# A change to a kernel

A Trainium2 kernel in Tile. Each change is traced through the code before it is run; then its result is given, and at the end why.

## The inputs

From the reference program:

~~~python
D_MODEL = 1024
BATCH = 1
SEQ = 512
DEPTH = 1
RET_HEADS = 4
RET_DK = 128
RET_DV = 256
RET_CHUNK = 128
FOX_HEADS = 8
FOX_DH = 64
FOX_BLOCK = 128
PEER_HEADS = 8
PEER_NKEYS = 128
PEER_NEXP = PEER_NKEYS * PEER_NKEYS
PEER_DQ = 256
PEER_HALF = PEER_DQ // 2
PEER_TOPK = 16
PEER_TOK_BLOCK = 128
PLE_DIM = 256
LN_EPS = 1e-5
ROPE_BASE = 10000.0
ALPHA = (2.0 * DEPTH) ** 0.25
BETA = (8.0 * DEPTH) ** -0.25
RET_QK_W = RET_HEADS * RET_DK
RET_V_W = RET_HEADS * RET_DV
FOX_W = FOX_HEADS * FOX_DH
IN_SPLITS = (RET_QK_W, RET_QK_W, RET_V_W, RET_V_W, FOX_W, FOX_W, FOX_W, FOX_HEADS, D_MODEL, D_MODEL)
N_IN = sum(IN_SPLITS)
kernel_name = "hybrid_retention_fox_peer_deepnorm"
_drawn_inputs = setup_inputs
def setup_inputs(seed: int = 0) -> dict:
    key = jax.random.key(seed)
    ks = jax.random.split(key, 24)
    f32 = jnp.float32
    D = D_MODEL
    nrm = lambda k, shape, s: jax.random.normal(k, shape, f32) * s
    return {
        "x": nrm(ks[0], (BATCH, SEQ, D), 1.0),
        "p": nrm(ks[1], (DEPTH, BATCH, SEQ, PLE_DIM), 1.0),
        "ln_emb_g": 1.0 + nrm(ks[2], (D,), 0.02),
        "ln_emb_b": nrm(ks[3], (D,), 0.02),
        "w_in": nrm(ks[4], (DEPTH, D, N_IN), D ** -0.5),
        "b_forget": 2.0 + nrm(ks[5], (DEPTH, FOX_HEADS), 0.5),
        "b_branch_gate": nrm(ks[6], (DEPTH, 2, D), 0.02),
        "w_ret_o": nrm(ks[7], (DEPTH, RET_V_W, D), RET_V_W ** -0.5),
        "w_fox_o": nrm(ks[8], (DEPTH, FOX_W, D), FOX_W ** -0.5),
        "w_out": nrm(ks[9], (DEPTH, D, D), BETA * D ** -0.5),
        "ln1_g": 1.0 + nrm(ks[10], (DEPTH, D), 0.02),
        "ln1_b": nrm(ks[11], (DEPTH, D), 0.02),
        "w_peer_q": nrm(ks[12], (DEPTH, D, PEER_HEADS * PEER_DQ), D ** -0.5),
        "peer_sub_keys": nrm(ks[13], (DEPTH, PEER_HEADS, 2, PEER_NKEYS, PEER_HALF), PEER_HALF ** -0.5),
        "peer_u": nrm(ks[14], (DEPTH, PEER_NEXP, D), D ** -0.5),
        "peer_v": nrm(ks[15], (DEPTH, PEER_NEXP, D), BETA * PEER_HEADS ** -0.5),
        "w_ple_gate": nrm(ks[16], (DEPTH, D, D), D ** -0.5),
        "b_ple_gate": nrm(ks[17], (DEPTH, D), 0.02),
        "w_ple": nrm(ks[18], (DEPTH, PLE_DIM, D), BETA * PLE_DIM ** -0.5),
        "ln2_g": 1.0 + nrm(ks[19], (DEPTH, D), 0.02),
        "ln2_b": nrm(ks[20], (DEPTH, D), 0.02),
    }
def setup_inputs(seed=0):
    import zlib
    import numpy as np
    out = dict(_drawn_inputs(seed))
    spreads = {}
    factors = {'b_branch_gate': 28.975, 'b_ple_gate': 28.296, 'ln2_g': 8.045, 'ln2_b': 8.365}
    for name, (base, spread) in spreads.items():
        noise = np.random.default_rng([zlib.crc32(name.encode()), seed]).standard_normal(out[name].shape)
        drawn = base * np.exp(spread * noise) if base else spread * noise
        out[name] = __import__('jax').numpy.asarray(drawn.astype(out[name].dtype))
    for name, factor in factors.items():
        out[name] = (out[name] * factor).astype(out[name].dtype)
    return out
~~~

## The kernel

This version passes the check below. Parts that the changes do not touch are left out, as marked.

~~~python
import math
from contextlib import ExitStack
import numpy as np
import concourse.bass as bass
import concourse.tile as tile
from concourse import mybir
from concourse._compat import with_exitstack
F32 = mybir.dt.float32
F32R = mybir.dt.float32r
U32 = mybir.dt.uint32
AF = mybir.ActivationFunctionType
ALU = mybir.AluOpType
PSUM = bass.MemoryType.PSUM
DRAM = bass.MemoryType.DRAM
S, D, P = 512, 1024, 128
NT = S // P
EPS = 1e-5
ALPHA = 2.0 ** 0.25
HEADS, K, NK = 8, 16, 128
NC = 112
LG = 4
DECAY = [1.0 - 2.0 ** (-5.0 - h) for h in range(4)]
def constants():
# ... lines 24 to 41 left out
    c["iota"] = np.tile(np.arange(P, dtype=np.float32), (P, 1))
    return c
def packed(w):
    return w.reshape(-1, 2, P, w.shape[1] // 512, 512).transpose(3, 0, 2, 1, 4)
def bcast(ap, n):
    return bass.AP(tensor=ap.tensor, offset=ap.offset, ap=[[0, P], [1, n]])
# ... lines 48 to 50 left out
    def __init__(self, t0, nt=2):
        self.t0, self.nt = t0, nt
        self.N, self.end = nt * P, t0 + nt
        self.blocks = range(t0, t0 + nt)
FIRST, REST = Group(0), Group(2)
class Borrow:
    TAGS = {"keys": "lg", "qs": "lg", "w": "sm", "cand": "sm"}
    def __init__(self, lender, pool):
        self.lender, self.pool = lender, pool
    def tile(self, shape, dt, tag, name, bufs=None):
        if tag not in self.TAGS:
            return self.pool.tile(shape, dt, tag=tag, name=name, bufs=bufs)
        to = self.TAGS[tag]
        return self.lender.tile(shape, dt, tag=to, name=name, bufs=LG if to == "lg" else None)
class Feed:
    def __init__(self):
        self.items, self.due, self.rate, self.when = [], 0.0, 0.0, None
    def step(self):
        while self.items:
            it = self.items[0]
            if isinstance(it, tuple):
                self.items.pop(0)
                it[0](*it[1:])
                return
            try:
                next(it)
                return
            except StopIteration:
                self.items.remove(it)
    def __call__(self, n=None):
        self.due += self.rate if n is None else n
        while self.due >= 1 and self.items and (self.when is None or self.when()):
            self.due -= 1
            self.step()
        if not self.items:
            self.due = 0.0
    def drain(self):
        while self.items:
            self.step()
        self.when = None
def width(ap):
    n = 1
    for d in ap.shape[1:]:
        n *= d
    return n
class Clock:
    ROW, BYTES = 1.2, 1.28
    def __init__(self):
        self.pe = self.dve = self.dma = 0.0
        self.before, self.pace, self.due = None, None, 0.0
    def matmul(self, a, kw):
        n, full = width(a[0]), a[1].dtype == F32
        self.pe += max(0.23, 0.00178 * n) if full else max(0.115, 0.015 + 0.00044 * n)
    def transpose(self, a, kw):
        self.pe += 0.14
    def vector(self, a, kw, more=0.0):
        self.before()
        n = width(a[1]) if len(a) > 1 and hasattr(a[1], "shape") else width(a[0])
        self.dve = max(self.dve, self.pe) + 0.07 + more + 0.00105 * max(n, width(a[0]))
    def search(self, a, kw):
        self.vector(a, kw, 0.075)
    def dma_start(self, a, kw):
        self.dma = max(self.dma, self.pe - 10) + a[0].shape[0] * width(a[0]) * 4 / 403e3
    def free(self):
        return self.dve <= self.pe
    def row(self):
        if self.pace:
            if self.due > self.pe or self.dve > self.pe + 6 or self.dma > self.pe + 2:
                return False
            self.due = max(self.due, self.pe - 3 * self.pace) + self.pace
        dma = max(self.dma, self.pe - 10) + self.BYTES
        dve = max(self.dve, self.pe - 12, dma) + self.ROW
        if not self.pace and dve > self.pe:
            return False
        self.dma, self.dve = dma, dve
        return True
    def meet(self):
        self.pe = self.dve = max(self.pe, self.dve)
class Timed:
    def __init__(self, engine, count):
        self.engine, self.count = engine, count
    def __getattr__(self, name):
        f, count = getattr(self.engine, name), self.count(name)
        def call(*a, **kw):
            if count and a:
                count(a, kw)
            return f(*a, **kw)
        return call
class Core:
    def __init__(self, nc, clock):
        self.nc = nc
        self.tensor = Timed(nc.tensor, lambda n: getattr(clock, n, None))
        self.vector = Timed(nc.vector, lambda n: clock.search if n in ("max_index", "match_replace") else clock.vector)
        self.sync, self.scalar = (Timed(e, lambda n: getattr(clock, n, None)) for e in (nc.sync, nc.scalar))
    def __getattr__(self, name):
        return getattr(self.nc, name)
def setup(ctx, tc, I):
    k = Ctx()
    k.clock = Clock()
    nc = Core(tc.nc, k.clock)
    k.nc, k.tc, k.I = nc, tc, I
    k.cp = ctx.enter_context(tc.tile_pool(name="cp", bufs=1))
    k.fp = ctx.enter_context(tc.tile_pool(name="fp", bufs=1))
    k.dr = ctx.enter_context(tc.tile_pool(name="dr", bufs=1, space=DRAM))
    k.tp = None
    k.n = 0
    k.feed, k.side, k.slow, k.fill = Feed(), Feed(), Feed(), Feed()
    k.later = []
    def flush():
        while k.later:
            f, *a = k.later.pop(0)
            f(*a)
    def rows():
        while k.feed.items and k.clock.row():
            k.feed.step()
    def tick():
        due, k.later = k.later, []
        for f, *a in due:
            f(*a)
        k.side()
        k.slow()
        k.fill()
        rows()
    k.tick, k.flush, k.clock.before = tick, flush, rows
    def slot(shape, dt, tag, name):
        pool = k.cp if tag in ("S1", "S2", "S3") else k.q1
        return pool.tile(shape, dt, tag=tag, name=name)
    k.slot = slot
    def uniq(s):
        k.n += 1
        return f"{s}_{k.n}"
    k.uniq = uniq
    return k
def rstd(k, dst, var, n):
    nc = k.nc
    v = k.tp.tile([P, n], F32, tag=f"rs_v{n}", name=k.uniq("v"))
    a = k.tp.tile([P, n], F32, tag=f"rs_a{n}", name=k.uniq("a"))
    nc.vector.tensor_scalar(v, var, EPS, None, op0=ALU.add)
    nc.scalar.activation(a, v, AF.Sqrt)
    nc.vector.reciprocal(dst, a)
    nc.vector.tensor_tensor(a, v, dst, op=ALU.mult)
    nc.vector.tensor_tensor(a, a, dst, op=ALU.mult)
    nc.vector.tensor_scalar(a, a, -0.5, 1.5, op0=ALU.mult, op1=ALU.add)
    nc.vector.tensor_tensor(dst, dst, a, op=ALU.mult)
def ln_stats(k, st, i, src):
    k.nc.vector.bn_stats(st[:, i, :], src)
def ln_tile(k):
    return k.tp.tile([P, 2, 6], F32, tag="ln_st", bufs=4, name=k.uniq("st"))
def layer_norm(k, dst, src, g, b, st=None, share=True):
    nc = k.nc
    mv = k.tp.tile([P, 2], F32, tag="ln_mv", name=k.uniq("mv"))
    rs = k.tp.tile([P, 1], F32, tag="ln_rs", name=k.uniq("rs"))
    if st is None:
        st = ln_tile(k)
        for i in range(2):
            ln_stats(k, st, i, src[:, i * 512:(i + 1) * 512])
    nc.vector.bn_aggr(mv, st)
    rstd(k, rs, mv[:, 1:2], 1)
    for i in (1, 0):
        sl = slice(i * 512, (i + 1) * 512)
        x = src[i] if isinstance(src, list) else src[:, sl]
        nc.vector.scalar_tensor_tensor(dst[:, sl], x, mv[:, 0:1], g[:, sl], op0=ALU.subtract, op1=ALU.mult)
        if i and share:
            nc.scalar.activation(dst[:, sl], dst[:, sl], AF.Copy, scale=rs)
            nc.gpsimd.tensor_tensor(dst[:, sl], dst[:, sl], b[:, sl], op=ALU.add)
        else:
            nc.vector.scalar_tensor_tensor(dst[:, sl], dst[:, sl], rs, b[:, sl], op0=ALU.mult, op1=ALU.add)
def split(k, hi, lo, src):
    k.nc.scalar.activation(hi, src, AF.Copy)
    k.nc.vector.tensor_tensor(lo, src, hi.bitcast(F32), op=ALU.subtract)
def transpose_block(k, src, dst, t, nch):
    nc = k.nc
    sl = slice(t * P, (t + 1) * P)
    for c0 in range(0, nch, 4):
        ps = k.px.tile([P, 4, P], F32, tag="px", name=k.uniq("tr"))
        for c in range(4):
            nc.tensor.transpose(ps[:, c, :], src[:, (c0 + c) * P:(c0 + c + 1) * P], k.ident)
        if isinstance(dst, tuple):
            split(k, dst[0][:, c0:c0 + 4, sl], dst[1][:, c0:c0 + 4, sl], ps)
        else:
            nc.scalar.activation(dst[:, c0:c0 + 4, sl], ps, AF.Copy)
def load_raw(k, src, c2, g):
    raw = k.wp.tile([P, 2, 512], F32, tag="wraw", name=k.uniq("wr"))
    k.nc.sync.dma_start(raw, src[g, c2])
    return raw
def part(x, c):
    return x[c // 4][:, c % 4, :] if isinstance(x, list) else x[:, c, :]
def proj(k, G, kind, src, col, act, kc, evac):
    nc = k.nc
    ps = [k.pp.tile([P, 512], F32, tag="pj", name=k.uniq("pj")) for _ in range(2)]
    for c2 in range(kc // 2):
        raw = load_raw(k, src, c2, col)
        if isinstance(act, tuple):
            wh = k.ws.tile([P, 2, 512], F32R, tag="whi", name=k.uniq("wh"))
            wl = k.ws.tile([P, 2, 512], F32R, tag="wlo", name=k.uniq("wl"))
# ... lines 246 to 268 left out
def tokens_load(k, G):
    for t in G.blocks:
        k.nc.sync.dma_start(k.h0[:, t, :], k.I["x"][t * P:(t + 1) * P, :])
        if t == 0:
            k.nc.sync.dma_start(k.g0, bcast(k.I["ln_emb_g"], D))
            k.nc.sync.dma_start(k.b0, bcast(k.I["ln_emb_b"], D))
def tokens_norm(k, t):
    layer_norm(k, k.h0[:, t, :], k.h0[:, t, :], k.g0, k.b0)
def rotary_to(k, G, dst):
    nc, tp = k.nc, k.tp
    ts = slice(G.t0 * P, G.end * P)
    def f(q, n, ps):
        sh = [P, n, G.N]
        sw = tp.tile(sh, F32, tag="sw", name=k.uniq("sw"))
        cos, sin = (c[:, None, ts].to_broadcast(sh) for c in (k.cos, k.sin))
        d = dst[:, q:q + n, :]
        nc.scalar.activation(sw[64:128], ps[0:64], AF.Copy)
        nc.scalar.activation(sw[0:64], ps[64:128], AF.Copy)
        nc.vector.tensor_tensor(d, ps, cos, op=ALU.mult)
        def rest():
            nc.vector.tensor_tensor(sw, sw, sin, op=ALU.mult)
            nc.vector.tensor_tensor(d, d, sw, op=ALU.add)
        k.later.append((rest,))
    return f
def copy_to(k, dst, scale=1.0):
    def f(q, n, ps):
        k.nc.scalar.activation(dst[:, q:q + n, :], ps, AF.Copy, scale=scale)
    return f
def retention(k, G, rq, z):
# ... lines 298 to 301 left out
    mv = tp.tile([P, nu, 2], F32, tag="gn_mv", name=k.uniq("mv"))
    rs = tp.tile([P, nu], F32, tag="gn_rs", name=k.uniq("rs"))
    sms = {}
    def scores(h):
        sm = sms[h] = tp.tile([P, sum(span)], F32, tag="sm", name=k.uniq("sm"))
        for j in range(G.end):
            n, m0 = span[j], max(j, G.t0)
            ps = k.px.tile([P, 512], F32, tag="px", name=k.uniq("rs"))
            nc.tensor.matmul(ps[:, :n], k.rk(j)[:, h, :], rq[:, h, (m0 - G.t0) * P:], start=True, stop=True)
            for b in range(n // P):
                far, o = m0 - j + b, off[j] + b * P
                nc.vector.scalar_tensor_tensor(sm[:, o:o + P], ps[:, b * P:(b + 1) * P], DECAY[h] ** (far * P),
                                               k.decay[:, int(far > 0), h, :], op0=ALU.mult, op1=ALU.mult)
    def values(h):
        sm = sms.pop(h)
        for u, i in enumerate(G.blocks):
            if u % 2 == 0:
                ps = k.px.tile([P, 2, 256], F32, tag="px", name=k.uniq("ry"))
# ... lines 320 to 323 left out
            st = tp.tile([P, 6], F32, tag="gn_st", name=k.uniq("st"))
# ... lines 325 to 341 left out
def forget_gates(k):
    nc, I = k.nc, k.I
    k.wf = k.q1.tile([P, 8, 8], F32, name="wf")
    nc.sync.dma_start(k.wf, I["w_forget"].rearrange("(c p) n -> p c n", p=P))
    k.bfg = k.q1.tile([P, 8], F32, name="bfg")
    nc.sync.dma_start(k.bfg, bcast(I["b_forget"], 8))
    k.wfs = [k.q1.tile([P, 8, 8], F32R, name=f"wf{i}") for i in range(2)]
    split(k, *k.wfs, k.wf)
    k.lf = k.q1.tile([P, 4, 8], F32, name="lf")
    zero = k.q1.tile([72, S], F32, name="zero")
    nc.vector.memset(zero, 0.0)
    k.pick = k.q1.tile([72, 8], F32R, name="pick")
    k.cT = k.q1.tile([72, S], F32R, name="cT")
# ... lines 355 to 358 left out
def forget_sums(k, G, act):
    nc, tp = k.nc, k.tp
    n1 = G.end * P
    pf = k.px.tile([P, G.nt, 8], F32, tag="px", name=k.uniq("pf"))
# ... lines 363 to 371 left out
    sh = [P, G.nt, 8]
    xf = tp.tile(sh, F32, tag="xf", name=k.uniq("xf"))
    ef = tp.tile(sh, F32, tag="ef", name=k.uniq("ef"))
# ... lines 375 to 379 left out
    pc = k.px.tile([P, 512], F32, tag="px", name=k.uniq("pc"))
# ... lines 381 to 385 left out
    hi, lo = k.cT[0:8, :n1], k.cT[64:72, :n1]
    nc.scalar.activation(hi, pc[:8, :n1], AF.Copy, scale=-1.0)
    nc.vector.scalar_tensor_tensor(lo, pc[:8, :n1], -1.0, hi.bitcast(F32), op0=ALU.mult, op1=ALU.subtract)
def forgetting_attention(k, G, fq, yf):
# ... lines 390 to 392 left out
    def logits(n):
        h, u = units[n]
        i, hp, hs = G.t0 + u, h // 2, slice((h % 2) * 64, (h % 2) * 64 + 64)
        if u == 0:
            heads[h] = tp.tile([P, G.nt], F32, tag="sums", name=k.uniq("sums"))
        n0, n1 = i * P, (i + 1) * P
        ps = k.px.tile([P, 512], F32, tag="px", name=k.uniq("lg"))
# ... lines 400 to 406 left out
        mx = tp.tile([P, 1], F32, tag="mx", name=k.uniq("mx"))
        nc.vector.tensor_reduce(mx, ps[:, :n1], axis=mybir.AxisListType.X, op=ALU.max, negate=True)
        lg = tp.tile([P, 512], F32, tag="lg", bufs=LG, name=k.uniq("l"))
        nc.scalar.activation(lg[:, :n1], ps[:, :n1], AF.Exp, bias=mx, accum_out=heads[h][:, u:u + 1])
        lgs[n], pss[n] = lg, ps
    def transposed(n):
        i, lg = G.t0 + units[n][1], lgs[n]
        tr = pss.pop(n).rearrange("p (a b) -> p a b", b=P)
        for j in range(i + 1):
            nc.tensor.transpose(tr[:, j, :], lg[:, j * P:(j + 1) * P], k.ident)
        nc.scalar.activation(lg.rearrange("p (a b) -> p a b", b=P)[:, :i + 1, :], tr[:, :i + 1, :], AF.Copy)
    def values(n):
        h, u = units[n]
        i, pT = G.t0 + u, lgs.pop(n).rearrange("p (a b) -> p a b", b=P)
        if u == 0:
            k.py = k.px.tile([P, G.nt, 64], F32, tag="py", bufs=1, name=k.uniq("py"))
        for j in range(i + 1):
            nc.tensor.matmul(k.py[:, u, :], pT[:, j, :], k.fv(j)[:, h * 64:(h + 1) * 64], start=j == 0, stop=j == i)
        if u == G.nt - 1:
            ri = tp.tile([P, G.nt], F32, tag="ri", name=k.uniq("ri"))
            nc.vector.reciprocal(ri, heads.pop(h))
            nc.vector.tensor_tensor(yf[:, :, h * 64:(h + 1) * 64], k.py,
                                    ri[:, :, None].to_broadcast([P, G.nt, 64]), op=ALU.mult)
# ... lines 430 to 437 left out
def swish(k, G, z, act):
    nc = k.nc
    for g in range(2):
        def f(q, ps):
            s = k.tp.tile([P, 512], F32, tag="lg", bufs=LG, name=k.uniq("si"))
            nc.scalar.activation(s, ps, AF.Silu)
            x = z[:, q, g * 512:(g + 1) * 512]
            k.later.append((lambda: nc.vector.tensor_tensor(x, x, s, op=ALU.mult),))
        proj(k, G, "N", k.I["w_in"], 4 + g, act, 8, f)
def branch_gates(k, G, dsts, act):
    nc = k.nc
    for gi, dst in enumerate(dsts):
        for g in range(2):
            def f(q, n, ps):
                for i in range(n):
                    c = g * 4 + q + i
                    nc.scalar.activation(dst(c), ps[:, i, :], AF.Sigmoid, bias=k.bbg[:, gi, c:c + 1])
            proj(k, G, "T", k.I["w_in"], 9 + gi * 2 + g, act, 8, f)
def residual(k, G, g, sts):
    nc = k.nc
    def f(q, ps):
        x = k.h0[:, G.t0 + q, g * 512:(g + 1) * 512]
        nc.vector.scalar_tensor_tensor(x, x, ALPHA, ps, op0=ALU.mult, op1=ALU.add)
        ln_stats(k, sts[q], g, x)
    return f
def load_ln1(k):
    g1 = k.tp.tile([P, D], F32, tag="gb", name=k.uniq("g1"))
    b1 = k.tp.tile([P, D], F32, tag="gb", name=k.uniq("b1"))
    k.nc.sync.dma_start(g1, bcast(k.I["ln1_g"], D))
    k.nc.sync.dma_start(b1, bcast(k.I["ln1_b"], D))
    return g1, b1
def attention(k, G, act, rq):
    nc, I, slot, side = k.nc, k.I, k.slot, k.side
    w_in, nt, N, parts = I["w_in"], G.nt, G.N, isinstance(act, tuple)
# ... lines 472 to 481 left out
    side.items, side.rate = [retention(k, G, rq, z)], 1
# ... lines 483 to 485 left out
    def f(q, ps):
        nc.scalar.activation(fv[:, q, :], ps, AF.Copy)
# ... lines 488 to 491 left out
    side.items, side.rate = [forgetting_attention(k, G, fq, yf)], 18 / 23
# ... lines 493 to 508 left out
        def f1(q, n, ps):
            d = sgr[:, g * 4 + q:g * 4 + q + n, :]
            nc.vector.tensor_tensor(d, ps, d, op=ALU.mult)
# ... lines 512 to 516 left out
        def f2(q, n, ps):
            c = slice(g * 4 + q, g * 4 + q + n)
            gf = sgf[g][:, q:q + n, :]
            nc.vector.tensor_tensor(gf, ps, gf, op=ALU.mult)
            nc.vector.tensor_tensor(sgr[:, c, :], sgr[:, c, :], gf, op=ALU.add)
            if parts:
                split(k, mh[:, c, :], mls[g][:, q:q + n, :], sgr[:, c, :])
        proj(k, G, "T", I["w_fox_o"], g, yT, 4, f2)
    return (mh, mls) if parts else sgr
def keys_values(k, G, act, rk, rv):
    nc = k.nc
    proj(k, G, "T", k.I["w_in"], 1, act, 8, rotary_to(k, G, rk))
    for g in range(2):
        def f(q, ps):
            nc.scalar.activation(rv[:, q, g * 512:(g + 1) * 512], ps, AF.Copy)
        proj(k, G, "N", k.I["w_in"], 2 + g, act, 8, f)
def first_blocks(k, unsplit):
# ... lines 534 to 544 left out
    mask = k.tp.tile([P, P], F32, tag="sm", name="mask")
# ... lines 546 to 554 left out
    k.side.items = [(tokens_load, k, REST)] + [(tokens_norm, k, t) for t in REST.blocks]
# ... lines 556 to 563 left out
    k.side.items, k.side.rate = [(transpose_block, k, k.h0[:, t, :], act, t - 2, 8) for t in REST.blocks], 0.5
# ... lines 565 to 588 left out
def product_keys(k, G, rp, kp, act):
    nc, I, nt = k.nc, k.I, G.nt
    s16 = rp.tile([P, nt, HEADS, 2, K], F32, tag=f"s16{G.t0}", bufs=1, name=k.uniq("s16"))
    i16 = rp.tile([P, nt, HEADS, 2, K], U32, tag=f"i16{G.t0}", bufs=1, name=k.uniq("i16"))
    def best(sc, t, hc):
        h, c = divmod(hc, 2)
        s2 = kp.tile([P, NK], F32, tag="s2", name=k.uniq("s2"))
        v, x = s16[:, t, h, c, :], i16[:, t, h, c, :]
        nc.vector.max(v[:, 0:8], sc)
        nc.vector.max_index(x[:, 0:8], v[:, 0:8], sc)
        nc.vector.match_replace(s2, v[:, 0:8], sc, -3.0e38)
        nc.vector.max(v[:, 8:16], s2)
        nc.vector.max_index(x[:, 8:16], v[:, 8:16], s2)
    def turned(g, qn, keys):
        ps = k.px.tile([P, 4, P], F32, tag="px", name=k.uniq("qt"))
        for c in range(4):
            nc.tensor.transpose(ps[:, c, :], qn[:, c, :], k.ident)
        qs = kp.tile([P, 4, P], F32, tag="qs", name=k.uniq("qs"))
        nc.scalar.activation(qs, ps, AF.Copy)
        for q in (0, 2):
            k.later.append((scores, g, q, 2, qs[:, q:q + 2, :], keys))
    def scores(g, q, n, qs, keys):
        sp = k.px.tile([P, nt * n, NK], F32, tag="px", name=k.uniq("sp"))
        for t in range(nt):
            for i in range(n):
                nc.tensor.matmul(sp[:, t * n + i, :], qs[:, i, t * P:(t + 1) * P], keys[:, q + i, :],
                                 start=True, stop=True)
        sc = kp.tile([P, nt * n, NK], F32, tag="sc", name=k.uniq("sc"))
        nc.scalar.activation(sc, sp, AF.Copy)
        for t in range(nt):
            for i in range(n):
                k.later.append((best, sc[:, t * n + i, :], t, g * 4 + q + i))
    for g in range(4):
        keys = kp.tile([P, 4, NK], F32, tag="keys", name=k.uniq("keys"))
        nc.sync.dma_start(keys.rearrange("p a b -> p (a b)"), I["keysT"][:, g * 512:(g + 1) * 512])
        def f(q, n, ps):
            qs = kp.tile([P, n, G.N], F32, tag="qs", name=k.uniq("qs"))
            nc.scalar.activation(qs, ps, AF.Copy)
            k.later.append((scores, g, q, n, qs, keys))
        def by_token(t, ps):
            qn = kp.tile([P, 4, P], F32, tag="qs", name=k.uniq("qn"))
            nc.scalar.activation(qn, ps, AF.Copy)
            k.later.append((turned, g, qn, keys))
        proj(k, G, "T" if nt > 1 else "N", I["w_peer_q"], g, act, 8, f if nt > 1 else by_token)
    if nt > 1:
        k.flush()
    return s16, i16
def embeddings(k):
    nc, I = k.nc, k.I
    k.pw = k.dr.tile([NT, P, D], F32, name="pw")
    pT, *w_ple = [k.slot([P, 2, 512], F32, tag, f"pw{tag}") for tag in ("H2", "H3", "H4")]
    def products(g, t):
        if t == 0:
            if g == 0:
                nc.sync.dma_start(pT, I["pT"].rearrange("(a p) n -> p a n", p=P))
            nc.sync.dma_start(w_ple[g], I["w_ple"][g, 0])
        ps = k.px.tile([P, 512], F32, tag="px", name=k.uniq("pw"))
        for a in range(2):
            nc.tensor.matmul(ps, pT[:, a, t * P:(t + 1) * P], w_ple[g][:, a, :], start=a == 0, stop=a == 1)
        w = k.tp.tile([P, 512], F32, tag="lg", bufs=LG, name=k.uniq("w"))
        nc.scalar.activation(w, ps, AF.Copy)
        nc.sync.dma_start(k.pw[t, :, g * 512:(g + 1) * 512], w)
# ... lines 651 to 653 left out
def embedding_gate(k, G, act, where, gs=(0, 1), scale=True):
    nc, I, h1 = k.nc, k.I, k.h0
    def tile(shape, what):
        if isinstance(where, dict):
            return k.slot(shape, F32, where[what], k.uniq(what))
        return where.tile(shape, F32, tag=what, bufs=1, name=k.uniq(what))
# ... lines 660 to 666 left out
        def add(x, d, w):
            nc.vector.tensor_tensor(d, w, d, op=ALU.mult)
            if scale:
                nc.vector.scalar_tensor_tensor(x, x, ALPHA, d, op0=ALU.mult, op1=ALU.add)
            else:
                nc.vector.tensor_tensor(x, x, d, op=ALU.add)
        def gate(t, ps):
            d = sg[:, t, :]
            nc.vector.tensor_tensor(d, ps, bple, op=ALU.add)
            nc.scalar.activation(d, d, AF.Sigmoid)
            k.later.append((add, h1[:, G.t0 + t, sl], d, pw[:, t, :]))
        proj(k, G, "N", I["w_ple_gate"], g, act, 8, gate)
    k.flush()
def select(k, rp, s16, i16, ki, kj, gate):
    nc = k.nc
    H = HEADS
    iff = rp.tile([P, H, 2, K], F32, tag="iff", bufs=1, name=k.uniq("iff"))
    nc.vector.tensor_copy(iff, i16)
    cand = rp.tile([P, H, NC], F32, tag="cand", bufs=1, name=k.uniq("cand"))
    for a0, a1, nb, o in ((0, 4, 16, 0), (4, 16, 4, 64)):
        sh = [P, H, a1 - a0, nb]
        nc.vector.tensor_tensor(cand[:, :, o:o + (a1 - a0) * nb].rearrange("p h (a b) -> p h a b", b=nb),
                                s16[:, :, 0, a0:a1][:, :, :, None].to_broadcast(sh),
                                s16[:, :, 1, 0:nb][:, :, None, :].to_broadcast(sh), op=ALU.add)
    yield
    pos = rp.tile([P, H, K], U32, tag="pos", bufs=1, name=k.uniq("pos"))
    tops = rp.tile([P, H, K], F32, tag="tops", bufs=1, name=k.uniq("tops"))
    for h in range(H):
        c2 = rp.tile([P, NC], F32, tag="c2", name=k.uniq("c2"))
        ts = tops[:, h, :]
        nc.vector.max(ts[:, 0:8], cand[:, h, :])
        nc.vector.max_index(pos[:, h, 0:8], ts[:, 0:8], cand[:, h, :])
        nc.vector.match_replace(c2, ts[:, 0:8], cand[:, h, :], -3.0e38)
        nc.vector.max(ts[:, 8:16], c2)
        nc.vector.max_index(pos[:, h, 8:16], ts[:, 8:16], c2)
        yield
    def u(tag, dt=U32):
        return rp.tile([P, H, K], dt, tag=tag, bufs=1, name=k.uniq(tag))
    al, ah, ra, rb, p12 = u("al"), u("ah"), u("ra"), u("rb"), u("p12")
    d = u("dd", F32)
    nc.vector.tensor_scalar(al, pos, 4, None, op0=ALU.logical_shift_right)
    nc.vector.tensor_scalar(ah, pos, 2, None, op0=ALU.logical_shift_right)
    nc.vector.scalar_tensor_tensor(d, ah, -12.0, al, op0=ALU.add, op1=ALU.subtract)
    nc.vector.scalar_tensor_tensor(d, pos, 64.0, d, op0=ALU.is_ge, op1=ALU.mult)
    nc.vector.tensor_tensor(ra, al, d, op=ALU.add)
    nc.vector.tensor_scalar(rb, pos, 15, None, op0=ALU.bitwise_and)
    nc.vector.tensor_scalar(p12, pos, 12, None, op0=ALU.bitwise_and)
    nc.vector.scalar_tensor_tensor(d, pos, 64.0, p12, op0=ALU.is_ge, op1=ALU.mult)
    nc.vector.tensor_tensor(rb, rb, d, op=ALU.subtract)
    yield
    for c, rank, dst in ((0, ra, ki), (1, rb, kj)):
        w = rp.tile([P, H, K, 8], F32, tag="w", bufs=1, name=k.uniq("w"))
        tab = iff[:, :, c, :]
        for n in (8, 4, 2, 1):
            m = rp.tile([P, H, K], U32, tag="m", name=k.uniq("m"))
            nc.vector.tensor_scalar(m, rank, n, None, op0=ALU.bitwise_and)
            sh = [P, H, K, n]
            mb = m[:, :, :, None].to_broadcast(sh)
            if n == 8:
                nc.scalar.activation(w, tab[:, :, None, 0:8].to_broadcast(sh), AF.Copy)
                nc.vector.copy_predicated(w, mb, tab[:, :, None, 8:16].to_broadcast(sh))
            else:
                nc.vector.copy_predicated(w[:, :, :, 0:n], mb, w[:, :, :, n:2 * n])
            yield
        nc.vector.tensor_copy(dst.rearrange("p (h c) -> p h c", c=K), w[:, :, :, 0])
    g4 = gate.rearrange("p (h c) -> p h c", c=K)
    nc.vector.tensor_tensor(g4, tops, tops[:, :, 0:1].to_broadcast([P, H, K]), op=ALU.subtract)
    nc.scalar.activation(gate, gate, AF.Exp)
    sm = rp.tile([P, H], F32, tag="gsm", name=k.uniq("gsm"))
    nc.vector.tensor_reduce(sm, g4, axis=mybir.AxisListType.X, op=ALU.add)
    nc.vector.reciprocal(sm, sm)
    nc.vector.tensor_tensor(g4, g4, sm[:, :, None].to_broadcast([P, H, K]), op=ALU.mult)
SG = 32
def by_slot(k, sp, routed):
    nc = k.nc
    ps = k.px.tile([P, 3, P], F32, tag="px", name=k.uniq("gt"))
    for i, src in enumerate(routed):
        nc.tensor.transpose(ps[:, i, :], src, k.ident)
    tr = sp.tile([P, 3, P], F32, tag="tr", bufs=1, name=k.uniq("gtr"))
    nc.scalar.activation(tr, ps, AF.Copy)
    return tr
def spread(k, sp, tr, n0, gd):
    nc = k.nc
    sh = [P, 8, P]
    iota = k.iota[:, None, :].to_broadcast(sh)
    def hot(u):
        a, b, c = sp.tile(sh, F32, tag="oa", name=k.uniq("oa")), k.obs[:, u % 2], u * 8
        for x, i in ((a, 0), (b, 1)):
            nc.vector.tensor_tensor(x, iota, tr[:, i, c:c + 8][:, :, None].to_broadcast(sh), op=ALU.is_equal)
        return a, b
    ahead = hot(0)
    for s in range(P // SG):
        for q in range(SG // 8):
            u = s * SG // 8 + q
            c = u * 8
            (a, b), ahead = ahead, hot(u + 1) if c + 8 < P else None
            if q == 0:
                stg = sp.tile([P, P, SG], F32, tag="stg", name=k.uniq("stg"))
            for m0 in (0, 4):
                gp = k.pp.tile([P, 4, P], F32, tag="pj", name=k.uniq("gp"))
                for m in range(4):
                    n = m0 + m
                    nc.scalar.activation(a[:, n, :], a[:, n, :], AF.Copy, scale=tr[:, 2, c + n:c + n + 1])
                    nc.tensor.matmul(gp[:, m, :], b[:, n, :], a[:, n, :], start=True, stop=True)
                n = q * 8 + m0
                nc.scalar.activation(stg[:, :, n:n + 4], gp.rearrange("p n i -> p i n"), AF.Copy)
                yield
        nc.scalar.dma_start(gd[:, :, n0 // SG + s], stg.rearrange("p (a i) n -> p a (i n)", i=4))
ROWS = 8
XTRA = 2
RES = 4
class Experts:
    def __init__(self, k, dense, gd, lead, ap, ph):
        self.k, self.gd, self.lead, self.ap, self.ph = k, gd, lead, ap, ph
        self.nd, self.ND = len(dense), len(dense) * P
        self.act, self.vw, self.gw, self.vraw = {}, {}, {}, {}
    def up(self, b, ps=None):
        k, nc, ND = self.k, self.k.nc, self.ND
        if b % 2 == 0:
            self.uraw = k.us.tile([P, 2, 8, P], F32, tag="uraw", name=k.uniq("ur"))
            nc.sync.dma_start(self.uraw, k.I["uT"][b // 2])
        if ps is None:
            ps = self.ph.tile([P, ND], F32, tag="hid", name=k.uniq("hid"))
        for c in range(8):
            nc.tensor.matmul(ps, self.uraw[:, b % 2, c, :], k.h1[:, c, :], start=c == 0, stop=c == 7)
        a = self.ap.tile([P, ND], F32, tag="a", bufs=self.lead + RES + XTRA, name=k.uniq("a"))
        nc.scalar.activation(a, ps, AF.Gelu)
        self.act[b] = a
    def fetch(self, b, dv):
        v = dv.tile([P, 2, D], F32, tag="vraw", name=self.k.uniq("vr"))
        self.k.nc.sync.dma_start(v, self.k.I["vP"][b // 2])
        self.vraw[b], self.vraw[b + 1] = v[:, 0], v[:, 1]
    def load(self, b, dp, dv):
        k, nc = self.k, self.k.nc
        if b not in self.vraw:
            self.fetch(b, dv)
        hi = dp.tile([P, D], F32R, tag="vhi", bufs=3, name=k.uniq("vh"))
        lo = dp.tile([P, D], F32R, tag="vlo", bufs=3, name=k.uniq("vl"))
        nc.scalar.activation(hi, self.vraw[b], AF.Copy)
        self.vw[b] = (hi, lo, self.vraw[b])
    def gate(self, b, dp):
        k, nc, ND = self.k, self.k.nc, self.ND
        if b % 4 == 0:
            g = dp.tile([P, ND // SG, 4, SG], F32, tag="gw", name=k.uniq("gw"))
# ... lines 811 to 817 left out
        ah = dp.tile([P, ND], F32R, tag="ah", bufs=4, name=k.uniq("ah"))
        al = dp.tile([P, ND], F32R, tag="al", bufs=3, name=k.uniq("al"))
        nc.scalar.activation(ah, a, AF.Copy)
        self.act[b] = (ah, al, a)
    def remainder(self, hi, lo, raw):
        self.k.nc.vector.tensor_tensor(lo, raw, hi.bitcast(F32), op=ALU.subtract)
    def down(self, b, acc, ms):
        nc = self.k.nc
        (ah, al, _), (vh, vl, _) = self.act[b], self.vw[b]
        for m in ms:
            sl = slice(m * P, (m + 1) * P)
            for g in range(2):
                vs = slice(g * 512, (g + 1) * 512)
                nc.tensor.matmul(acc[m][g], ah[:, sl], vh[:, vs], start=b == 0, stop=False, skip_group_check=True)
                nc.tensor.matmul(acc[m][g], ah[:, sl], vl[:, vs], start=False, stop=False, skip_group_check=True)
                nc.tensor.matmul(acc[m][g], al[:, sl], vh[:, vs], start=False, stop=b == NK - 1, skip_group_check=True)
class Gather:
    def __init__(self, k, pool, t, bufs):
        self.k, self.t = k, t
        self.x = pool.tile([P, D], F32, tag="xg", bufs=bufs, name=k.uniq("xg"))
        self.gate = pool.tile([P, HEADS * K], F32, tag="ggate", bufs=bufs, name=k.uniq("gg"))
        self.e = pool.tile([P, HEADS * K], U32, tag="geu", bufs=bufs, name=k.uniq("geu"))
        self.hid = pool.tile([P, HEADS * K], F32, tag="ghid", bufs=bufs, name=k.uniq("ghid"))
        k.nc.scalar.activation(self.x, k.h0[:, t, :], AF.Copy)
    def route(self, rp, s16, i16):
        k = self.k
        ki, kj = (rp.tile([P, HEADS * K], F32, tag=f"gk{i}", bufs=1, name=k.uniq("gk")) for i in range(2))
        yield from select(k, rp, s16, i16, ki, kj, self.gate)
        k.nc.vector.scalar_tensor_tensor(self.e, ki, float(NK), kj, op0=ALU.mult, op1=ALU.add)
        yield
    def rows(self):
        self.k.feed.items += [(self.up, c) for c in range(P)] + [(self.act,)] + [(self.down, c) for c in range(P)]
    def fetch(self, src, c):
        k = self.k
        pool, tag, n = k.rows[k.nrow % len(k.rows)]
        k.nrow += 1
        r = pool.tile([P, D], F32, tag=tag, bufs=n, name=k.uniq("row"))
        k.tc.nc.gpsimd.indirect_dma_start(out=r, out_offset=None, in_=src,
                                       in_offset=bass.IndirectOffsetOnAxis(ap=self.e[:, c:c + 1], axis=0))
        return r
    def up(self, c):
        r = self.fetch(self.k.I["peer_u"], c)
        self.k.tc.nc.vector.scalar_tensor_tensor(r, r, 1.0, self.x, op0=ALU.mult, op1=ALU.mult,
                                              accum_out=self.hid[:, c:c + 1])
    def act(self):
        nc = self.k.tc.nc
        nc.scalar.activation(self.hid, self.hid, AF.Gelu)
        nc.vector.tensor_tensor(self.hid, self.hid, self.gate, op=ALU.mult)
    def down(self, c):
        r, h1 = self.fetch(self.k.I["peer_v"], c), self.k.h0[:, self.t, :]
        self.k.tc.nc.vector.scalar_tensor_tensor(h1, r, self.hid[:, c:c + 1], h1, op0=ALU.mult, op1=ALU.add)
def channel(k, dense, lead, ctx):
    nc, tc, I = k.nc, k.tc, k.I
    gd = k.dr.tile([P, NK // 4, len(dense) * P // SG, 4 * SG], F32, name="gd")
    ap = ctx.enter_context(tc.tile_pool(name="ap", bufs=2))
    k.us = ctx.enter_context(tc.tile_pool(name="us", bufs=2))
    ph = ctx.enter_context(tc.tile_pool(name="ph", bufs=2, space=PSUM))
    ex = Experts(k, dense, gd, lead, ap, ph)
    k.fill.items, k.fill.rate = [(ex.up, b) for b in range(lead)], 8
    k.fill.when = lambda: len(k.fill.items) > RES and k.clock.dve > k.clock.pe + 2
    k.clock.pace, k.clock.due = 4.2, k.clock.pe
    c0 = ExitStack()
    with ExitStack() as c1:
        k.pp = c1.enter_context(tc.tile_pool(name="pp2", bufs=4, space=PSUM))
        k.px = c1.enter_context(tc.tile_pool(name="px2", bufs=2, space=PSUM))
        rp = c0.enter_context(tc.tile_pool(name="rp", bufs=2, side="right"))
        routed = [[rp.tile([P, HEADS * K], F32, bufs=1, name=f"rt{n}_{i}") for i in range(3)] for n in range(2)]
        with ExitStack() as c2:
            k.wp = c2.enter_context(tc.tile_pool(name="wp2", bufs=3))
            kp = c2.enter_context(tc.tile_pool(name="kp", bufs=2))
            s16, i16 = product_keys(k, REST, rp, kp, k.h1)
            k.side.items, k.side.rate = [select(k, rp, s16[:, 0], i16[:, 0], *routed[0])], 2.25
            embedding_gate(k, REST, k.h1, kp)
            k.side.drain()
        with ExitStack() as c2:
            sp = c2.enter_context(tc.tile_pool(name="sp", bufs=2))
            k.obs = k.slot([P, 2, 8, P], F32, "S2", "ob")
            k.iota = sp.tile([P, P], F32, tag="iota", bufs=1, name="iota")
            nc.sync.dma_start(k.iota, I["iota"])
            k.side.items, k.side.rate = [select(k, rp, s16[:, 1], i16[:, 1], *routed[1])], 0.65
            for n in range(len(dense)):
                k.fill()
                tr = by_slot(k, sp, routed[n])
                if n == len(dense) - 1:
                    c0.close()
                    dv = ctx.enter_context(tc.tile_pool(name="dv", bufs=2, side="right"))
                    for b in (0, 2):
                        ex.fetch(b, dv)
                for _ in spread(k, sp, tr, n * P, gd):
                    k.tick()
                k.side.drain()
            k.fill.drain()
    k.clock.before = lambda: None
    dp = ctx.enter_context(tc.tile_pool(name="dp", bufs=2))
    po = ctx.enter_context(tc.tile_pool(name="po", bufs=1, space=PSUM))
    acc = [[po.tile([P, 512], F32, name=f"acc{m}_{g}") for g in range(2)] for m in range(len(dense))]
    k.tp = dp
    near, far = (k.gp, "row", ROWS), (dp, "row2", 1)
    k.rows = [near] * ROWS + [far]
    gb = k.slot([P, 2, D], F32, "S2", "gb2")
    g2, b2 = gb[:, 0, :], gb[:, 1, :]
    def finish(t):
        layer_norm(k, k.h0[:, t, :], k.h0[:, t, :], g2, b2, share=False)
        nc.sync.dma_start(I["out"][t * P:(t + 1) * P, :], k.h0[:, t, :])
    for t in FIRST.blocks:
        k.feed.items.insert(max(0, len(k.feed.items) - (2 * P + 1) * (FIRST.end - 1 - t)), (finish, t))
    pace = len(k.feed.items) / (NK - 6)
    for b in range(2):
        ex.load(b, dp, dv)
    for i in range(RES):
        ex.up(lead + i, acc[i // 2][i % 2][:, :ex.ND])
    for b in range(2):
        ex.remainder(*ex.vw[b])
    k.feed(6)
    for b in range(3):
        ex.gate(b, dp)
    nc.sync.dma_start(g2, bcast(I["ln2_g"], D))
    nc.sync.dma_start(b2, bcast(I["ln2_b"], D))
# ... lines 936 to 938 left out
    for b in range(NK):
        if b + 2 < NK:
            ex.load(b + 2, dp, dv)
        while done < NK and done < lead + RES + (NK - lead - RES) * (b + 1) / (NK - 6):
            ex.up(done)
            done += 1
        if b + 3 < NK:
            ex.gate(b + 3, dp)
        k.feed(pace / 2)
        if b + 2 < NK:
            ex.remainder(*ex.vw[b + 2])
        k.feed(pace / 2)
        if b + 2 < NK:
            ex.remainder(*ex.act[b + 2])
        if b < NK - 2:
            ex.down(b, acc, range(len(dense)))
        if b == 0:
            for m, t in enumerate(dense):
                for g in range(2):
                    nc.vector.tensor_tensor(acc[m][g], acc[m][g], k.h0[:, t, g * 512:(g + 1) * 512], op=ALU.add)
    assert not k.feed.items
    for m, t in enumerate(dense):
        for b in (NK - 2, NK - 1):
            ex.down(b, acc, (m,))
        st = ln_tile(k)
        for g in range(2):
            ln_stats(k, st, g, acc[m][g])
        layer_norm(k, k.h0[:, t, :], acc[m], g2, b2, st=st, share=m < len(dense) - 1)
        for g in range(2):
            sl = slice(g * 512, (g + 1) * 512)
            nc.sync.dma_start(I["out"][t * P:(t + 1) * P, sl], k.h0[:, t, sl])
@with_exitstack
def decoder_layer(ctx, tc, I, lead):
    k = setup(ctx, tc, I)
    k.ident = k.cp.tile([P, P], F32, name="ident")
    tc.nc.sync.dma_start(k.ident, I["ident"])
    k.h0 = k.slot([P, NT, D], F32, "S1", "h0")
    with ExitStack() as c1:
        k.wp = c1.enter_context(tc.tile_pool(name="wp", bufs=3))
        k.pp = c1.enter_context(tc.tile_pool(name="pp", bufs=4, space=PSUM))
        k.px = c1.enter_context(tc.tile_pool(name="px", bufs=3, space=PSUM))
        k.q1 = q1 = c1.enter_context(tc.tile_pool(name="q1", bufs=1))
        k.tp = c1.enter_context(tc.tile_pool(name="tp", bufs=2))
        k.g0 = k.tp.tile([P, D], F32, tag="gb", name="g0")
        k.b0 = k.tp.tile([P, D], F32, tag="gb", name="b0")
        trig = q1.tile([P, 2, S], F32, name="trig")
        k.cos, k.sin = trig[:, 0, :], trig[:, 1, :]
        k.decay = q1.tile([P, 2, 4, P], F32, name="decay")
        k.tri = q1.tile([P, P], F32, name="tri")
        k.ones = q1.tile([P, 1], F32, name="ones")
        tc.nc.vector.memset(k.ones, 1.0)
        k.cmask = q1.tile([P, P], F32R, name="cmask")
        k.identr = q1.tile([P, P], F32R, name="identr")
        k.bbg = q1.tile([P, 2, 8], F32, name="bbg")
        c2 = ExitStack()
        k.ws = c2.enter_context(tc.tile_pool(name="ws", bufs=2, side="right"))
        act, rq = first_blocks(k, c2.close)
        k.gp = ctx.enter_context(tc.tile_pool(name="gp", bufs=1, side="right"))
        k.rows, k.nrow = [(k.gp, "row", ROWS)], 0
        rp = Borrow(k.tp, c2.enter_context(tc.tile_pool(name="rp0", bufs=2, side="right")))
        h1 = k.slot([P, 8, FIRST.N], F32, "S2", "h1f0")
        in_order = {mybir.EngineType.DVE, mybir.EngineType.Pool, mybir.EngineType.PE}
        ctx.enter_context(tc.manual_schedule(engines=in_order))
        k.clock.meet()
        for u, t in enumerate(FIRST.blocks):
            transpose_block(k, k.h0[:, t, :], h1, u, 8)
            g = Gather(k, k.fp, t, FIRST.nt)
            s16, i16 = product_keys(k, Group(t, 1), rp, rp, h1[:, :, u * P:(u + 1) * P])
            feed = k.slow if u else k.side
            feed.items = [(int,)] * 9 + [g.route(rp, s16[:, 0], i16[:, 0]), (g.rows,)]
            feed.rate = 0 if u else 3
        x = k.h0[:, 0:2, 512:]
        tc.nc.scalar.activation(x, x, AF.Copy, scale=ALPHA)
        embedding_gate(k, FIRST, h1, {"pw": "H5", "bple": "H6", "sg": "S3"}, (0,))
        rk, rv = k.slot([P, 4, REST.N], F32, "H2", "rk"), k.slot([P, REST.nt, D], F32, "S5", "rv")
        rk0, rv0 = k.rk, k.rv
        k.rk = lambda j: rk[:, :, (j - 2) * P:(j - 1) * P] if j > 1 else rk0(j)
        k.rv = lambda j: rv[:, j - 2, :] if j > 1 else rv0(j)
        keys_values(k, REST, act, rk, rv)
        k.side.drain()
        last_blocks(k, act, rq, h1)
        k.slow.drain()
        c2.close()
    channel(k, list(REST.blocks), lead, ctx)
def kernel(**inputs):
    import concourse.bacc as _bacc
    from concourse.bass_utils import run_bass_kernel_spmd as _run
    a = {n: np.asarray(v) for n, v in inputs.items()}
    arrays = {n: a[n][0] for n in ("x", "b_forget", "b_branch_gate", "ln1_g", "ln1_b", "b_ple_gate",
                                   "ln2_g", "ln2_b", "peer_u", "peer_v")}
# ... lines 1029 to 1037 left out
    arrays.update(constants())
    arrays = {f"in_{n}": np.ascontiguousarray(v) for n, v in arrays.items()}
    nc = _bacc.Bacc("TRN2", target_bir_lowering=False, num_devices=1)
    aps = {n[3:]: nc.dram_tensor(n, list(v.shape), mybir.dt.from_np(v.dtype), kind="ExternalInput").ap()
           for n, v in arrays.items()}
    aps["out"] = nc.dram_tensor("out_0", [S, D], F32, kind="ExternalOutput").ap()
    with tile.TileContext(nc, schedule_with_timeline_sim=True) as tc:
        decoder_layer(tc, aps, 46)
    r = _run(nc, [arrays], core_ids=[0])
    return r.results[0]["out_0"].reshape(1, S, D)
~~~

## The check

Each version is built for the chip and then run in the instruction-level simulator with its race detector on. The run must end, and the outputs must be finite and agree with the reference within bounds. A version can fail by a data race, a semaphore race, a deadlock, NaN or inf, wrong values, a read of memory that it has not written, or a refusal by the build. The simulator fills memory that was never written with NaN and refuses most reads of bytes that still belong to an earlier tile. Tile gives a tile its slot at its first write; tiles of one tag take their slots in the order in which the code first writes them, while other ready work may be reordered; a deadlock over slots is found when the kernel is built. The race detector takes semaphore waits and drains, with what follows from them, as order. Queue order serves between TensorE's matmuls and transposes, except in the row-tile case below; on another engine it does not order a compute instruction's write after an earlier compute instruction's read, whatever the distance. It also counts as data races, when nothing orders them, two engines on one PSUM bank and 32-partition quadrant, reads included; two matmuls from different row tiles of one tiling mode into one bank and quadrant; and two Pool instructions in which different Q7 cores both read or both write the same 16 partitions, the cores being counted from each operand's start partition. A wait on an engine's compute instruction covers its earlier compute instructions. Most reads of SBUF or PSUM bytes last written under another tensor's name are refused, padding included.

## Change 1, to the kernel above

~~~diff
--- before.py
+++ after.py
@@ -94,7 +94,7 @@
         n *= d
     return n
 class Clock:
-    ROW, BYTES = 1.2, 1.28
+    ROW, BYTES = 1.2, 1.36
     def __init__(self):
         self.pe = self.dve = self.dma = 0.0
         self.before, self.pace, self.due = None, None, 0.0
@@ -110,18 +110,16 @@
     def search(self, a, kw):
         self.vector(a, kw, 0.075)
     def dma_start(self, a, kw):
-        self.dma = max(self.dma, self.pe - 10) + a[0].shape[0] * width(a[0]) * 4 / 403e3
+        self.dma = max(self.dma, self.pe - 10) + a[0].shape[0] * width(a[0]) * 4 / 385e3
     def free(self):
         return self.dve <= self.pe
     def row(self):
-        if self.pace:
-            if self.due > self.pe or self.dve > self.pe + 6 or self.dma > self.pe + 2:
+        dma = max(self.dma, self.pe - 10) + self.BYTES
+        dve = max(self.dve, self.pe - 12, dma) + self.ROW
+        if dve > self.pe:
+            if not self.pace or self.due > self.pe or dve > self.pe + 6:
                 return False
             self.due = max(self.due, self.pe - 3 * self.pace) + self.pace
-        dma = max(self.dma, self.pe - 10) + self.BYTES
-        dve = max(self.dve, self.pe - 12, dma) + self.ROW
-        if not self.pace and dve > self.pe:
-            return False
         self.dma, self.dve = dma, dve
         return True
     def meet(self):
@@ -151,6 +149,7 @@
     k.nc, k.tc, k.I = nc, tc, I
     k.cp = ctx.enter_context(tc.tile_pool(name="cp", bufs=1))
     k.fp = ctx.enter_context(tc.tile_pool(name="fp", bufs=1))
+    k.wp = ctx.enter_context(tc.tile_pool(name="wp", bufs=3))
     k.dr = ctx.enter_context(tc.tile_pool(name="dr", bufs=1, space=DRAM))
     k.tp = None
     k.n = 0
@@ -800,7 +799,7 @@
         k, nc = self.k, self.k.nc
         if b not in self.vraw:
             self.fetch(b, dv)
-        hi = dp.tile([P, D], F32R, tag="vhi", bufs=3, name=k.uniq("vh"))
+        hi = k.wp.tile([P, D], F32R, tag="wraw", name=k.uniq("vh"))
         lo = dp.tile([P, D], F32R, tag="vlo", bufs=3, name=k.uniq("vl"))
         nc.scalar.activation(hi, self.vraw[b], AF.Copy)
         self.vw[b] = (hi, lo, self.vraw[b])
@@ -883,7 +882,6 @@
         rp = c0.enter_context(tc.tile_pool(name="rp", bufs=2, side="right"))
         routed = [[rp.tile([P, HEADS * K], F32, bufs=1, name=f"rt{n}_{i}") for i in range(3)] for n in range(2)]
         with ExitStack() as c2:
-            k.wp = c2.enter_context(tc.tile_pool(name="wp2", bufs=3))
             kp = c2.enter_context(tc.tile_pool(name="kp", bufs=2))
             s16, i16 = product_keys(k, REST, rp, kp, k.h1)
             k.side.items, k.side.rate = [select(k, rp, s16[:, 0], i16[:, 0], *routed[0])], 2.25
@@ -906,7 +904,9 @@
                 for _ in spread(k, sp, tr, n * P, gd):
                     k.tick()
                 k.side.drain()
-            k.fill.drain()
+            while k.fill.items:
+                k.fill.step()
+                k.clock.before()
     k.clock.before = lambda: None
     dp = ctx.enter_context(tc.tile_pool(name="dp", bufs=2))
     po = ctx.enter_context(tc.tile_pool(name="po", bufs=1, space=PSUM))
@@ -974,7 +974,6 @@
     tc.nc.sync.dma_start(k.ident, I["ident"])
     k.h0 = k.slot([P, NT, D], F32, "S1", "h0")
     with ExitStack() as c1:
-        k.wp = c1.enter_context(tc.tile_pool(name="wp", bufs=3))
         k.pp = c1.enter_context(tc.tile_pool(name="pp", bufs=4, space=PSUM))
         k.px = c1.enter_context(tc.tile_pool(name="px", bufs=3, space=PSUM))
         k.q1 = q1 = c1.enter_context(tc.tile_pool(name="q1", bufs=1))
~~~

### Trace

**Step 1. The diff, hunk by hunk.**
- `Clock.BYTES` goes from 1.28 to 1.36: trace-time pacing only.
- `dma_start` divisor goes from 403e3 to 385e3, and `row()` is rewritten: they decide when `k.feed.step()` is called while tracing.
- `setup` opens `k.wp` (name "wp", bufs=3) on `ctx`, after `cp` and `fp`. Its tag `wraw` is [P,2,512] F32, 4 KiB × 3.
- `Experts.load`: `hi` [P,1024] F32R moves from `dp` tag `vhi` (3 slots) to `k.wp` tag `wraw` (3 slots).
- `channel`: pool "wp2", which lived only in the first `c2`, is removed.
- `k.fill.drain()` becomes a loop of `k.fill.step()` and `k.clock.before()`.
- `decoder_layer`: pool "wp" on `c1` is removed.

**Step 2. Pacing.** Can the new `row()` change the order within the feed? `rows()` still calls `k.feed.step()`, which takes `items[0]`. The list holds 128 `up`, `act`, 128 `down` per block, so only the placement between other instructions moves. With `pace` None, the new test returns False exactly when `dve > self.pe`, as before. With pace 4.2, a row may go without advancing `due` when it fits. Neither case touches a buffer. Tile derives the dependencies from the accesses.

**Step 3. The drain loop.** `Feed.step` on `(ex.up, b)` pops it and runs it; when the list is empty the `while` ends. `k.clock.before` is still `rows` here, since the line `k.clock.before = lambda: None` follows. `rows` may call `Gather.fetch`, whose `k.rows` at this point is `[(k.gp, "row", ROWS)]`, an open pool. `k.fill.when` is not reset to None, but no later line calls `k.fill()`. It closes. Does the smaller feed later matter? `pace = len(k.feed.items) / (NK - 6)` is computed from what remains, and `assert not k.feed.items` is reached after 128 calls of that pace, more than the needed 122.

**Step 4. `hi` in the `wraw` ring.** The slot is max(2·512·4, 1024·4) = 4096 bytes, so dtype and shape fit. ScalarE writes `hi`, VectorE reads it as F32, and TensorE reads it as F32R under its own tile: written before read. Ring: `load(0)`, `load(1)`, then in trip b `load(b+2)`, `down(b)`. Trip 0 has hi 0, 1, 2 live, which is three slots. Trip 1's `load(3)` needs slot 0, whose last reader is `down(0)`, already issued. In trip 125 `load(127)` needs the slot of hi 124, read by `down(124)`. In the last trips 126 and 127 live on until the tail, two slots. The earlier `wraw` users (weights of `proj`) finish before. No cycle over slots appears, and three slots is what `vhi` had.

**Step 5. The space while `sp` is open.** Question: does `wp` now stand in a phase where "wp2" did not? Previously "wp2" closed with the first `c2`, before `sp` opened. Now `wp` is open until the kernel ends. The pools live at the same time in the second `c2`, in bytes per partition:
- `cp`: ident 512; S1 `h0` 4·1024·4 = 16384; S2 holds `k.obs` [P,2,8,P] = 8192; `k.h1`, read as `k.h1[:, c, :]` with 8 chunks of 256 columns, is 8192. It must outlive `c1` and cannot be in S2 beside `obs`; its allocating line is left out, but those bytes are needed in any pool. Sum 33280.
- `fp`: xg 4096·2; ggate, geu, ghid 512·2 each. Sum 11264.
- `wp`: 12288.
- `ap`: tag `a` has `bufs = lead + RES + XTRA` = 46+4+2 = 52 of 256·4 = 1024. Sum 53248.
- `us`: 2·8·128·4 = 8192, × 2 = 16384.
- `gp`: 8 rows of 4096 = 32768.
- `sp`: stg 128·32·4 = 16384 × 2; oa 4096 × 2; tr 1536; iota 512. Sum 43008.

Together these are 33280 + 11264 + 12288 + 53248 + 16384 + 32768 + 43008 = 202240 bytes, or 197.5 KiB.

**Step 6. The right side beside it.** For n = 0, `rp` is still open, since `c0.close()` comes only at the last n. Its tags: s16 2048; i16 2048; six routed tiles 3072; iff 1024; cand 8·112·4 = 3584; pos and tops 1024; c2 448·2 = 896; al, ah, ra, rb, p12, dd 3072; w 8·16·8·4 = 4096; m 512·2 = 1024; gsm 32·2 = 64. Sum 21952. The total is 224192 bytes, 218.9 KiB.

For n = 1, `rp` is replaced by `dv`: 2·1024·4 = 8192 × 2 = 16384. The total is 218624 bytes, 213.5 KiB.

**Step 7. Against the limit.** The Trainium skill's page "SBUF — State Buffer" gives 224 KiB active per partition with 16 KiB kept for DMA descriptors, so about 208 KiB are usable. The first total exceeds it by 11200 bytes and the second by about 5,800. As a check on the sum, the version before is 224192 − 12288 = 211904 bytes, which fits by 1088; that agrees with its passing and with `lead` = 46 being nearly as large as fits. `decoder_layer(tc, aps, 46)` is unchanged, so nothing gives the 12 KiB back in this phase.

**Step 8. Could the pools overlap?** `ap`, `us` and `gp` are on `ctx`, and `ex.up` and the row gathers run during `spread`. `wp` stays open for `ex.load`, so pool `sp` cannot be placed on its bytes. The pool `kp`, which used to stand with "wp2", is about 23 KiB, so the first phase was never the peak.

**Step 9. The other phases.** In the last phase `wp` gains 12288 and `dp` loses `vhi`, also 12288: balanced. In `c1` the same pool merely moves outward. The left-out lines of proj do not affect the sum in step 5.

**Step 10. Weighing.** The ring, the written bytes and the pacing hold. The one fault is space: a weights pool kept open through the `sp` phase, where the passing version had about 1 KiB left. It is certain on any schedule and would be met while the kernel is built. The forecast is a refusal for lack of SBUF.

Verdict before the run: the build refuses it (chance of passing: 7 in 100).

### Result

The version was refused by the build.

~~~text
ValueError: Not enough space for pool "sp" with 42 kb per partition, max_allocated=0 in MemoryType.SB. There was 30.90625 kb per partition left
  Pool allocated at kernel.py:891
  line 1044, in kernel: decoder_layer(tc, aps, 46)
~~~

## Trying a fix

Steps 5 to 7 found this fault: "sp" wants 42 KiB and 30.90625 are left, 11.09375 too few, beside step 7's 11200 bytes. Tag `a` costs 1024 bytes per `lead`, so twelve fewer return the 12288 of `wp` and keep the shared `wraw` ring.

~~~diff
--- before.py
+++ after.py
@@ -1042,5 +1042,5 @@
     aps["out"] = nc.dram_tensor("out_0", [S, D], F32, kind="ExternalOutput").ap()
     with tile.TileContext(nc, schedule_with_timeline_sim=True) as tc:
-        decoder_layer(tc, aps, 46)
+        decoder_layer(tc, aps, 34)
     r = _run(nc, [arrays], core_ids=[0])
     return r.results[0]["out_0"].reshape(1, S, D)
~~~

Tag `a` falls from 52 to 40 slots, so 42.90625 KiB stand against 42; eleven fewer would still miss. The new `lead` stays even for the `uraw` pairs. In trip b, `up` stays below 38 + 90(b+1)/122: ahead of `gate(b + 3)`, and reusing slots only after their `remainder`. More blocks move into the last loop, and the row placement shifts. A fault hidden behind the refusal remains possible, but the space arithmetic is firm. Chance of passing: 83 in 100.

The patched version read memory that it had not written, or went out of bounds.

~~~text
RuntimeError: Attempt to read data for sbuf tensor gb2_8258 (id: 1259) accessed memory that's potentially conflicting with
  - ob_7023 (line 176, id: 1132)
~~~

### A second try, on top of the first

The first cause is gone: the build passes and the simulator runs; another fault now shows. The read tensor is `gb2`; `ob`, the last writer of those bytes, is `k.obs`; both take `S2`. `finish` reads `g2` and `b2`, yet their DMAs are written only after `k.feed(6)` and `ex.gate`. The queue position of `finish(0)` is `max(0, len - 257)`. The rewritten `row()` and the draining loop can take more rows beforehand; with at most 262 items left, `finish(0)` falls within those six steps, reading `gb2` before its first write in program order, so no dependency on the DMA arises. The final `layer_norm` comes after the DMAs, which leaves this early call. A repair must put both loads ahead of every feed; directly after `g2, b2` holds for any row count.

~~~diff
--- before.py
+++ after.py
@@ -917,4 +917,6 @@
     gb = k.slot([P, 2, D], F32, "S2", "gb2")
     g2, b2 = gb[:, 0, :], gb[:, 1, :]
+    nc.sync.dma_start(g2, bcast(I["ln2_g"], D))
+    nc.sync.dma_start(b2, bcast(I["ln2_b"], D))
     def finish(t):
         layer_norm(k, k.h0[:, t, :], k.h0[:, t, :], g2, b2, share=False)
@@ -932,6 +934,4 @@
     for b in range(3):
         ex.gate(b, dp)
-    nc.sync.dma_start(g2, bcast(I["ln2_g"], D))
-    nc.sync.dma_start(b2, bcast(I["ln2_b"], D))
     for b in range(2):
         ex.remainder(*ex.act[b])
~~~

Both halves of `gb2` are now written before any `finish` can be traced, so each read waits for its DMA. The DMAs wait for the last matmuls on `ob`, all earlier in program order, so no cycle over `S2` arises. Space and tile counts stay as they were. An early `finish(0)` still follows all rows of its block. The remaining risk is another fault of the earlier feed that this read hid. Chance of passing: 86 in 100.

The patched version passed the check.

The pass confirms space and load order; `finish(0)` still runs, now behind both loads. It cures both faults, though not run on a chip, and gives up twelve early `up` blocks. Not proven: whether `gb2` was already read early at lead 46. "A repair must put both loads ahead" is false: inserting `finish` later would serve too. The first forecast guessed at left-out lines for where `done` starts and the earliest `remainder` calls.

## Why change 1 failed

Pools open together must fit in one partition: the message shows the rule, and the SBUF page gives the size, about 208 KiB usable. Before the change, "wp2" closed with the first `c2`, ahead of `sp`, which left 928 bytes to spare. Moving `hi` out of `dp` returns its space only in the last phase, when `sp` is already closed.

The first try, not the refused build, met a second rule: memory must be written before it is read. A dependency is drawn from accesses in the order in which the code makes them, so a load written after its reader cannot protect that reader. Here `Clock` decides while the code is traced how many rows are taken early, and so when `finish(0)` is called. The kernel above passed with the loads after `k.feed(6)`, so more than 262 items must have been left there; the count itself is not printed.

On a chip. The build refuses this version, so no program exists and nothing reaches a chip.

The trace in hindsight. The cause of the refusal was reached properly: step 5 saw `wp` stand beside `sp`, and step 7 compared the sum with the limit. The 43008 bytes for `sp` match the message.

Step 7 is false in its margins. "exceeds it by 11200 bytes": the message gives 11360. "fits by 1088": it is 928. Its additions recount correctly; the 160 bytes missing from the total or the limit are not located by the message. The home of `k.h1` in step 5 rested on a left-out line.

Step 2 rightly said that only the placement of rows moves, but its "Neither case touches a buffer" passed over what a moved call reads. Step 3 tested whether the feed empties in time, not whether `finish` could come before the loads of `g2` and `b2`. So step 10's "the written bytes and the pacing hold" is not safe: the first try met that read, at lead 34. Whether lead 46 would meet it too was not run, since the build stopped first. The ring of step 4 ran in the patched version without complaint.

To carry over. When a pool is moved to an outer scope, add it to every phase it now spans, counting pools on both sides, and check that whatever was removed in exchange was open in that same phase. When pacing moves queued calls, check that everything the earliest possible call reads is written before it in the code.
